# A change to a kernel

A Trainium2 kernel in raw Bass. Each change is traced through the code before it is run; then its result is given, and at the end why.

## The inputs

From the reference program:

~~~python
D_MODEL = 1024
BATCH = 1
SEQ = 1024
DEPTH = 1
ATTN_HEAD_DIM = 64
ATTN_WIDTH = D_MODEL // 2
ATTN_HEADS = ATTN_WIDTH // ATTN_HEAD_DIM
HGRN_EXPAND = 128
HGRN_WIDTH = D_MODEL - ATTN_WIDTH
HGRN_HEADS = HGRN_WIDTH // HGRN_EXPAND
HGRN_HEAD_V = HGRN_WIDTH // HGRN_HEADS
IN_SPLITS = (ATTN_WIDTH, ATTN_WIDTH, ATTN_WIDTH, ATTN_HEADS,
             HGRN_WIDTH, HGRN_WIDTH, HGRN_WIDTH, HGRN_WIDTH)
IN_PROJ_WIDTH = 3 * ATTN_WIDTH + ATTN_HEADS + 4 * HGRN_WIDTH
Q_BLOCK = 128
HGRN_CHUNK = 64
N_GROUPS = 4
EXPERTS_PER_GROUP = 4
N_EXPERTS = N_GROUPS * EXPERTS_PER_GROUP
TOP_K_IN_GROUP = 2
D_EXPERT = D_MODEL // 2
NORM_EPS = 1e-6
kernel_name = "hybrid_fox_hgrn2_hmoe_adaln_layer"
_drawn_inputs = setup_inputs
def setup_inputs(seed: int = 0) -> dict:
    key = jax.random.key(seed)
    ks = jax.random.split(key, 21)
    f32 = jnp.float32
    def nrm(k, shape, s):
        return jax.random.normal(k, shape, f32) * s
    return {
        "x": nrm(ks[0], (BATCH, SEQ, D_MODEL), 1.0),
        "c": nrm(ks[1], (BATCH, D_MODEL), 1.0),
        "w_ada": nrm(ks[2], (DEPTH, D_MODEL, 6 * D_MODEL), D_MODEL ** -0.5),
        "b_ada": nrm(ks[3], (DEPTH, 6 * D_MODEL), 0.02),
        "norm1_g": 1.0 + nrm(ks[4], (DEPTH, D_MODEL), 0.02),
        "w_in": nrm(ks[5], (DEPTH, D_MODEL, IN_PROJ_WIDTH), D_MODEL ** -0.5),
        "b_fox": 1.0 + nrm(ks[6], (DEPTH, ATTN_HEADS), 0.1),
        "q_norm_g": 1.0 + nrm(ks[7], (DEPTH, ATTN_HEAD_DIM), 0.02),
        "k_norm_g": 1.0 + nrm(ks[8], (DEPTH, ATTN_HEAD_DIM), 0.02),
        "attn_out_g": 1.0 + nrm(ks[9], (DEPTH, ATTN_WIDTH), 0.02),
        "hgrn_lb": nrm(ks[10], (DEPTH + 1, HGRN_WIDTH), 1.0),
        "hgrn_out_g": 1.0 + nrm(ks[11], (DEPTH, HGRN_WIDTH), 0.02),
        "w_out": nrm(ks[12], (DEPTH, D_MODEL, D_MODEL), D_MODEL ** -0.5),
        "norm2_g": 1.0 + nrm(ks[13], (DEPTH, D_MODEL), 0.02),
        "w_router_group": nrm(ks[14], (DEPTH, D_MODEL, N_GROUPS), D_MODEL ** -0.5),
        "b_router_group": nrm(ks[15], (DEPTH, N_GROUPS), 0.01),
        "w_router_expert": nrm(ks[16], (DEPTH, D_MODEL, N_EXPERTS), D_MODEL ** -0.5),
        "b_router_expert": nrm(ks[17], (DEPTH, N_EXPERTS), 0.01),
        "w_gate": nrm(ks[18], (DEPTH, N_EXPERTS, D_MODEL, D_EXPERT), D_MODEL ** -0.5),
        "w_up": nrm(ks[19], (DEPTH, N_EXPERTS, D_MODEL, D_EXPERT), D_MODEL ** -0.5),
        "w_down": nrm(ks[20], (DEPTH, N_EXPERTS, D_EXPERT, D_MODEL), D_EXPERT ** -0.5),
    }
def setup_inputs(seed=0):
    import zlib
    import numpy as np
    out = dict(_drawn_inputs(seed))
    spreads = {}
    factors = {'norm1_g': 3.594,
     'q_norm_g': 8.0,
     'k_norm_g': 7.905,
     'attn_out_g': 34.152,
     'hgrn_out_g': 16.491,
     'b_router_group': 64.0,
     'b_router_expert': 64.0,
     'b_fox': 2.854,
     'norm2_g': 8.0}
    for name, (base, spread) in spreads.items():
        noise = np.random.default_rng([zlib.crc32(name.encode()), seed]).standard_normal(out[name].shape)
        drawn = base * np.exp(spread * noise) if base else spread * noise
        out[name] = jnp.asarray(drawn.astype(out[name].dtype))
    for name, factor in factors.items():
        out[name] = (out[name] * factor).astype(out[name].dtype)
    return out
~~~

## The kernel

This version passes the check below. Parts that the changes do not touch are left out, as marked.

~~~python
from contextlib import ExitStack
import concourse.bass as bass
from concourse import mybir
P = 128
D = 1024
KD = D // P
SEQ = 1024
NT = SEQ // P
HALF = 512
AH, DH = 8, 64
AW = AH * DH
AUG = DH + 2
GH, DK = 4, 128
GW = GH * DK
LEVELS = 7
# ... lines 16 to 18 left out
F = 512
KF = F // P
# ... lines 21 to 26 left out
C_AQ, C_AK, C_AV, C_AF = 0, AW, 2 * AW, 3 * AW
C_HQ = 3 * AW + AH
C_HF, C_HI, C_HG = C_HQ + GW, C_HQ + 2 * GW, C_HQ + 3 * GW
# ... lines 30 to 35 left out
ds = bass.ds
class Steps:
    def __init__(self, eng, sem):
        self.eng, self.sem, self.base, self.n = eng, sem, 0, 0
    def did(self, ins):
        ins.then_inc(self.sem, 1)
        self.n += 1
    def done(self):
        self.eng.wait_ge(self.sem, self.base + self.n)
    def then(self, ins):
        self.did(ins)
        self.done()
# ... lines 48 to 50 left out
def wait_alone(eng, sem, value):
    eng.wait_ge(sem, value)
    eng.nop().then_inc(PASSED[0], 1)
PASSED = []
def one(ap, keep=0):
    if len(ap.shape) == 3 + keep:
        return ap.rearrange("p a c t -> p (a c) t" if keep else "p a t -> p (a t)")
    return ap
def over(ap, axis, shape):
    return ap.unsqueeze(axis).broadcast_to(shape)
def build(nc, a):
    with ExitStack() as kernel_memory:
        def keep(name, shape, dt=F32):
            return kernel_memory.enter_context(nc.sbuf_tensor(name, shape, dt))
        PASSED[:] = [kernel_memory.enter_context(nc.semaphore("passed"))]
        ps = kernel_memory.enter_context(nc.psum_tensor("ps", [P, 8, HALF], F32))
        c = {
            "ident": keep("ident", [P, P]),
            "ones": keep("ones", [P, P]),
# ... lines 70 to 75 stand in the diff
            "lg": keep("lg", [P, NT, NR]),
            "brt": keep("brt", [P, NR]),
            "mod": keep("mod", [P, 4, D]),
        }
        with ExitStack() as m:
            for n in ("ao", "ho"):
# ... lines 82 to 88 stand in the diff
            project_out(nc, a, c, ps)
        experts(nc, a, c, ps)
def normalise(nc, a, c, ps):
    with ExitStack() as m:
        def sb(name, shape, dt=F32):
# ... lines 94 to 142 stand in the diff
                v.did(pool.memset(c["ident"][:, :], 0.0))
                v.did(pool.memset(c["ones"][:, :], 1.0))
                pool.memset(c["eps"][:, :], EPS).then_inc(s_eps, 1)
                v.did(pool.memset(c["upto"][:, :], 1.0))
                v.did(pool.memset(c["before"][:, :], 1.0))
                v.then(pool.memset(c["causal"][:, :], 0.0))
                def keep_where(t, op, fill):
                    pool.affine_select(out=t[:, :], in_=t[:, :], compare_op=op, fill=fill, base=0,
                                       pattern=[[1, P]], channel_multiplier=-1).then_inc(s_const, 1)
                keep_where(c["ident"], ALU.not_equal, 1.0)
                keep_where(c["upto"], ALU.is_ge, 0.0)
                keep_where(c["before"], ALU.is_gt, 0.0)
                pool.affine_select(out=c["causal"][:, :], in_=c["causal"][:, :], compare_op=ALU.is_ge, fill=-FAR,
# ... lines 156 to 258 stand in the diff
            return m.enter_context(nc.sbuf_tensor(name, shape, dt))
# ... lines 260 to 266 stand in the diff
        xv = sb("xv", [P, 2, NT, 2 * DK])
        ug = sb("ug", [P, 2, NT, DK])
        kend = sb("kend", [P, SEQ])
# ... lines 270 to 272 left out
        sc = sb("sc", [P, NT, P])
        kx = sb("kx", [P, NT, P])
        st = sb("st", [P, NT, DK])
        masks = sb("masks", [P, LEVELS, P], I32)
        ti, si = sb("ti", [P, P], I32), sb("si", [P, P], I32)
        tf, ge = sb("tf", [P, P]), sb("ge", [P, LEVELS + 1, P])
        reset = sb("reset", [P, SEQ], mybir.dt.bfloat16)
# ... lines 280 to 286 stand in the diff
        s_f, s_lf, s_dk, s_ek, s_ec = (sem(f"h_{n}") for n in ("f", "lf", "dk", "ek", "ec"))
        s_d, s_x, s_l = (sem(f"h_{n}") for n in ("d", "x", "l"))
        s_kend, s_kt, s_kte, s_u, s_st = (sem(f"h_{n}") for n in ("kend", "kt", "kte", "u", "st"))
        s_g, s_ge, s_o, s_os, s_oe, s_qk, s_po = (sem(f"h_{n}") for n in ("g", "ge", "o", "os", "oe", "qk", "po"))
        s_kc = sem("h_kc")
        s_sub, s_raw, s_ss, s_rt = sem("h_sub"), sem("h_raw"), sem("h_ss"), sem("h_rt")
        w_in = a["w_in"][0].rearrange("(k p) n -> p k n", p=P)
        UNITS = 4 + NT
        GR = [0, 2]
        with nc.Block() as block:
            @block.sync
            def _(sp):
                sp.dma_start(lbx[:, :, :], a["hgrn_lb"].rearrange("l (h p) -> p l h", p=P),
                             allow_slow_non_contiguous=True).then_inc(s_k, 16)
                sp.dma_start(gout[:, :], a["hgrn_out_g"][0].partition_broadcast(P)).then_inc(s_k, 16)
                def load_t(h):
# ... lines 303 to 311 stand in the diff
                    load_t(h)
                    sp.wait_ge(s_pj, h * UNITS)
                    load_v(h)
            @block.gpsimd
            def _(pool):
                pool.iota(ti[:, :], [[1, P]], base=0, channel_multiplier=0).then_inc(s_po, 1)
                pool.iota(si[:, :], [[0, P]], base=0, channel_multiplier=1).then_inc(s_po, 1)
                pool.memset(reset[:, :], 1.0).then_inc(s_po, 1)
                pool.wait_ge(s_po, 3)
                pool.memset(reset[:, :].rearrange("p (c t) -> p c t", t=P)[:, :, 0:1], 0.0).then_inc(s_po, 1)
            @block.scalar
            def _(act):
                act.wait_ge(s_k, 32)
                act.wait_ge(s_sub, 1)
                act.activation(lbw[:, :, :], lbw[:, :, :], ACT.Exp).then_inc(s_a, 1)
                def copy_out(u, h, par):
                    act.wait_ge(s_pj, h * UNITS + u + 1)
                    bank = ps[:, 6 + u % 2]
                    if u == 0:
                        act.wait_ge(s_raw, h + 1)
                    if u < 2:
                        act.activation(uf[:, par, u * HALF:(u + 1) * HALF], bank, ACT.Exp,
                                       scale=-1.0).then_inc(s_pje, 1)
                    elif u < 4:
                        b = u - 2
                        act.copy(xq[:, par, b * HALF:(b + 1) * HALF], bank).then_inc(s_e, 1)
                        act.activation(uq[:, par, b * HALF:(b + 1) * HALF], bank, ACT.Exp,
# ... lines 339 to 344 stand in the diff
                    act.wait_ge(s_d, h * LEVELS + l + 1)
                    act.activation(lev[:, l % LB], lev[:, l % LB], ACT.Exp).then_inc(s_x, 1)
                def log_f(h):
                    act.wait_ge(s_f, h + 1)
                    act.activation(kend[:, :], kend[:, :], ACT.Ln).then_inc(s_lf, 1)
# ... lines 350 to 385 left out
                with act.Fori(0, GH - 1) as h:
                    head(h, True)
                head(GH - 1, False)
            @block.vector
            def _(dve):
                dve.wait_ge(s_k, 32)
                v = Steps(dve, s_v)
                v.then(dve.tensor_tensor(lb[:, :], lbx[:, 0], lbx[:, 1], ALU.max))
                dve.tensor_tensor(lbw[:, :, :], lbx[:, :, :], over(lb[:, :], 1, [P, 2, GH]),
                                  ALU.subtract).then_inc(s_sub, 1)
                dve.wait_ge(s_a, 1)
                v.then(dve.tensor_tensor(oml[:, :], lbw[:, 0], lbw[:, 1], ALU.add))
                v.then(dve.reciprocal(oml[:, :], oml[:, :]))
# ... lines 399 to 403 left out
                v.then(dve.tensor_tensor(tf[:, :], tf[:, :], c["before"][:, :], ALU.mult))
# ... lines 405 to 425 left out
                def running_sums(h):
                    cum = one(uf[:, h % 2])
# ... lines 428 to 548 left out
            def _(pe):
                def unit(u, h, ahead):
                    out = ps[:, 6 + u % 2]
                    if u == 0:
# ... lines 553 to 558 stand in the diff
                        if u < 4:
# ... lines 560 to 567 stand in the diff
                    if n == 0:
                        pe.wait_ge(s_kte, 2 * h + 2)
                        pe.wait_ge(s_ge, h * (LEVELS + 1) + 1)
# ... lines 571 to 626 left out
def attention(nc, a, c, ps):
    with ExitStack() as m:
        def sb(name, shape, dt=F32):
            return m.enter_context(nc.sbuf_tensor(name, shape, dt))
        def sem(name):
            return m.enter_context(nc.semaphore(name))
        wq = sb("wq", [P, KD, 3, DH])
        raw = sb("raw", [P, 2, NT, 3 * DH])
        sqr = sb("sqr", [P, NT, 2 * DH])
        qk = sb("qk", [P, NT, 2, AUG])
# ... lines 637 to 643 left out
        ss = sb("ass", [P, NT, 2])
        gqk = sb("gqk", [P, 2, DH])
        gatt = sb("gatt", [P, AW])
        wada = sb("wada2", [P, KD, HALF])
        acc = sb("acc", [P, HALF])
        blank = sb("blank", [P, D])
        brow = sb("brow2", [1, HALF])
        s_k, s_w, s_ada_w = sem("a_k"), sem("a_w"), sem("a_adaw")
        s_pj, s_cp, s_pje, s_norm, s_kt, s_qt, s_qT, s_kT = (
            sem(f"a_{n}") for n in ("pj", "cp", "pje", "norm", "kt", "qt", "qT", "kT"))
        s_s, s_nm, s_p, s_t, s_te0, s_te1, s_pv, s_o1 = (
# ... lines 655 to 660 stand in the diff
        mod = c["mod"][:, :, :].rearrange("p a (b n) -> p (a b) n", n=HALF)
        groups = [[(g, min(4, qi + 1 - 4 * g)) for g in range(qi // 4 + 1)] for qi in range(NT)]
# ... lines 663 to 668 left out
        def copy_group(eng, copy, q, size, h, done):
            eng.wait_ge(s_t, h * NG + q + 2)
            eng.wait_ge(s_pv, h * NT + (tile_of[q - 4] + 1 if q >= 4 else 0) + 1)
            copy(pT[:, q % 4, 0:size].rearrange("p b q -> p (b q)"), ps[:, 4 + q % 2, 0:size * P]).then_inc(done, 1)
# ... lines 673 to 678 stand in the diff
                def head_weights(h):
                    for n, col in enumerate((C_AQ, C_AK, C_AV)):
                        sp.dma_start(wq[:, :, n], w_in[:, :, ds(h * DH + col, DH)]).then_inc(s_w, 16)
                def ada_weights(h):
                    sp.dma_start(wada[:, :, :], w_ada[:, :, ds(h * HALF + 2 * D, HALF)]).then_inc(s_ada_w, 16)
                    sp.dma_start(brow[:, :], a["b_ada"][0:1, ds(h * HALF + 2 * D, HALF)]).then_inc(s_ada_w, 16)
# ... lines 685 to 692 left out
            def _(pool):
                pool.memset(blank[:, :], 0.0).then_inc(s_blank, 1)
                pool.wait_ge(s_blank, 1)
                with pool.Fori(MINT, MAXT) as t:
                    pool.dma_start(a["y_dram"][ds(t * P, P), :], blank[:, :]).then_inc(s_bl, 16)
                v = Steps(pool, s_pool)
                def half(h):
                    v.base, v.n = h * 5, 0
# ... lines 701 to 707 stand in the diff
                    v.then(pool.tensor_tensor(acc[0:1, :], acc[0:1, :], brow[:, :], ALU.add))
                    pool.nop().then_inc(s_acc, 1)
                with pool.Fori(0, AH) as h:
# ... lines 711 to 713 left out
            def _(act):
                def copy_out(i, h, par, bank=7):
                    act.wait_ge(s_pj, h * NT + i + 1)
                    if i == 0 and not (isinstance(h, int) and h == 0):
# ... lines 718 to 726 stand in the diff
                    act.copy(qT[:, b * HALF:(b + 1) * HALF], ps[0:AUG, (7, 0)[b]]).then_inc(s_qT, 1)
                def qk_root(h):
                    act.wait_ge(s_pje, h * 2 * NT + 2 * NT)
                    act.activation(ss[:, :, :], ss[:, :, :], ACT.Sqrt, scale=1.0 / DH, bias=c["eps"][:, :]).then_inc(s_rt, 1)
# ... lines 731 to 733 left out
                def head(h, prev, more):
                    for i in range(NT):
                        act.wait_ge(s_nm, h * NT + i + 1)
                        act.wait_ge(s_t, h * NG + (first[i - 1] if i >= 2 else 0) + 1)
                        act.activation(p[:, i % 2, 0:(i + 1) * P], scores(i)[:, 0:(i + 1) * P], ACT.Exp,
                                       bias=nm[:, i:i + 1], accum_out=rsum[:, i:i + 1]).then_inc(s_p, 1)
# ... lines 740 to 744 left out
                        for n, (g, size) in enumerate(groups[i]):
                            q = first[i] + n
                            if q % 2 == 0:
                                copy_group(act, act.copy, q, size, h, s_te0)
# ... lines 749 to 762 stand in the diff
                head(0, False, True)
                with act.Fori(1, AH - 1) as h:
                    head(h, True, True)
                head(AH - 1, True, False)
                out_root(AH - 1)
# ... lines 768 to 774 stand in the diff
                def norm_a(h):
                    dve.wait_ge(s_cp, h * NT + NT)
                    r = raw[:, h % 2]
                    if len(r.shape) == 4:
                        r = r.rearrange("p a t n -> p (a t) n")
                    dve.wait_ge(s_rt, h + 1)
# ... lines 781 to 784 left out
                    v.did(dve.tensor_copy(qk[:, :, 0, DH:DH + 1], c["cum"][:, :, ds(h, 1)]))
                    v.did(dve.tensor_copy(qk[:, :, 1, DH + 1:DH + 2], c["ncum"][:, :, ds(h, 1)]))
# ... lines 787 to 853 left out
            def _(pe):
# ... lines 855 to 902 left out
                def turn_q(b, h):
                    for i in range(4):
                        last = pe.transpose(ps[0:AUG, (7, 0)[b], i * P:(i + 1) * P], qk[:, 4 * b + i, 0], c["ident"][:, :])
                    last.then_inc(s_qt, 1)
                def project_next(i, h):
                    if i == 0:
# ... lines 909 to 915 stand in the diff
                    pe.wait_ge(s_qT, 2 * h + 2)
                    score(0, h)
                    ada(h)
                    for i in range(NT):
                        if i == 0:
                            score(1, h)
                        if more:
                            for j in PROJECT[i][:1]:
# ... lines 924 to 926 left out
                        if more and i == NT - 1:
                            pe.wait_ge(s_norm, h + 2)
# ... lines 929 to 935 stand in the diff
                            for j in PROJECT[i][1:]:
                                project_next(j, h)
# ... lines 938 to 942 left out
                    values(NT - 1, h)
                pe.wait_ge(s_w, 48)
# ... lines 945 to 956 stand in the diff
                head(0, True)
                with pe.Fori(1, AH - 1) as h:
                    head(h, True)
                head(AH - 1, False)
PROJECT = [(0, 1), (2, 3), (4, 5), (6,), (7,), (), (), ()]
A_STEPS = 19
def project_out(nc, a, c, ps):
    with ExitStack() as m:
        def sb(name, shape, dt=F32):
            return m.enter_context(nc.sbuf_tensor(name, shape, dt))
        def sem(name):
            return m.enter_context(nc.semaphore(name))
        wo = sb("wo", [P, KD, D])
        cat, catT = sb("cat", [P, D]), sb("catT", [P, KD, P])
        xt, x1, sq, h2 = sb("oxt", [P, D]), sb("x1", [P, D]), sb("osqr", [P, D]), sb("h2", [P, D])
        h2T = sb("h2T", [P, KD, P])
        g2 = sb("g2", [P, D])
        wr = sb("wr", [P, KD, NR])
        ss, rs = sb("oss2", [P, 1]), sb("ors", [P, 1])
        s_wo, s_k, s_x, s_cat, s_ct, s_cte, s_mm = (sem(f"o_{n}") for n in ("wo", "k", "x", "cat", "ct", "cte", "mm"))
        s_x1, s_sq, s_h2, s_st, s_ht, s_hte, s_r, s_re, s_v, s_y, s_c0 = (
            sem(f"o_{n}") for n in ("x1", "sq", "h2", "st", "ht", "hte", "r", "re", "v", "y", "c0"))
        s_rt = sem("o_rt")
        x3 = a["x"].rearrange("b s d -> (b s) d")
        with nc.Block() as block:
            @block.sync
            def _(sp):
                sp.dma_start(wo[:, :, :], a["w_out"][0].rearrange("(k p) n -> p k n", p=P)).then_inc(s_wo, 16)
                sp.dma_start(wr[:, :, 0:G], a["w_router_group"][0].rearrange("(k p) n -> p k n", p=P)).then_inc(s_k, 16)
                sp.dma_start(wr[:, :, G:NR], a["w_router_expert"][0].rearrange("(k p) n -> p k n", p=P)).then_inc(s_k, 16)
                sp.dma_start(g2[:, :], a["norm2_g"][0].partition_broadcast(P)).then_inc(s_k, 16)
# ... lines 988 to 1011 left out
            def _(act):
# ... lines 1013 to 1018 left out
                def h_out(i):
                    for b in range(2):
                        act.wait_ge(s_ht, 2 * i + b + 1)
                        act.wait_ge(s_r, i + 1)
                        act.copy(h2T[:, 4 * b:4 * b + 4].rearrange("p k t -> p (k t)"), ps[:, 4 + b]).then_inc(s_hte, 1)
                def square(i):
                    act.wait_ge(s_x1, i + 1)
                    act.activation(sq[:, :], x1[:, :], ACT.Square, accum_out=ss[:, :]).then_inc(s_sq, 1)
                    act.wait_ge(s_sq, i + 1)
                    act.activation(rs[:, :], ss[:, :], ACT.Sqrt, scale=1.0 / D, bias=c["eps"][:, :]).then_inc(s_rt, 1)
# ... lines 1029 to 1039 left out
            def _(dve):
# ... lines 1041 to 1048 left out
                def tile(i, first):
# ... lines 1050 to 1053 left out
                    for b in range(2):
                        dve.wait_ge(s_mm, 2 * i + b + 1)
                        cols = slice(b * HALF, (b + 1) * HALF)
# ... lines 1057 to 1073 left out
            def _(pe):
# ... lines 1075 to 1083 left out
                def product(i):
                    pe.wait_ge(s_cte, 2 * i + 2)
                    if not (isinstance(i, int) and i == 0):
                        pe.wait_ge(s_y, i)
                    for b in range(2):
                        for k in range(KD):
                            last = pe.matmul(ps[:, 2 + b], catT[:, k], wo[:, k, b * HALF:(b + 1) * HALF],
                                             start=(k == 0), stop=(k == KD - 1))
                        last.then_inc(s_mm, 1)
# ... lines 1093 to 1122 left out
def experts(nc, a, c, ps):
    with ExitStack() as m:
        def sb(name, shape, dt=F32):
            return m.enter_context(nc.sbuf_tensor(name, shape, dt))
        def sem(name):
            return m.enter_context(nc.semaphore(name))
        slot = sb("slot", [P, 2, NT], I32)
        wts = sb("wts", [P, 2, NT])
        raw = [sb("raw_g", [P, KD, F]), sb("raw_u", [P, KD, F]), sb("raw_d", [P, KF, D])]
# ... lines 1132 to 1267 left out
                    v.then(dve.tensor_tensor_scan(inc[:, :], c["ones"][:, 0:NE], nt_[:, :], 0.0, ALU.mult, ALU.add))
                    v.did(dve.tensor_tensor_scan(prk[:, :], c["ones"][:, 0:NE], has[:, :], 0.0, ALU.mult, ALU.add))
# ... lines 1270 to 1284 left out
                    v.then(dve.tensor_tensor_scan(enf[:, :], c["ones"][:, 0:TS], ef[:, :], 0.0, ALU.mult, ALU.add))
# ... lines 1286 to 1314 left out
        with ExitStack() as t_:
            def tb(name, shape, dt=F32):
                return t_.enter_context(nc.sbuf_tensor(name, shape, dt))
# ... lines 1318 to 1323 left out
            (s_rows, s_gat, s_xt, s_xh, s_xl, s_gmm, s_umm, s_dmm, s_sil, s_act, s_at, s_ah, s_al, s_y0, s_y1, s_yst) = (
                t_.enter_context(nc.semaphore(f"t_{n}")) for n in
# ... lines 1326 to 1460 left out
                    def product(out, xs, k, part, cols, first, last_):
                        (h_, l_), wh, wl = xs, high[part][:, k, cols], low[part][:, k, cols]
                        pe.matmul(out, h_[:, k], wh, start=first, stop=False)
                        pe.matmul(out, h_[:, k], wl, start=False, stop=False)
                        return pe.matmul(out, l_[:, k], wh, start=False, stop=last_)
# ... lines 1466 to 1509 left out
        with ExitStack() as t_:
            def tb(name, shape, dt=F32):
                return t_.enter_context(nc.sbuf_tensor(name, shape, dt))
            y1, y2, xo, ro = (tb(n, [P, 2, D]) for n in ("cy1", "cy2", "cx", "cr"))
            s_y1, s_y1b, s_x, s_xb, s_v, s_out, s_done, s_ro = (
                t_.enter_context(nc.semaphore(f"c_{n}")) for n in ("y1", "y1b", "x", "xb", "v", "out", "done", "ro"))
# ... lines 1516 to 1575 left out
~~~

## The check

Each version is built for the chip and then run in the instruction-level simulator with its race detector on. The run must end, and the outputs must be finite and agree with the reference within bounds. A version can fail by a data race, a semaphore race, a deadlock, NaN or inf, wrong values, a read of memory that it has not written, or a refusal by the build. The simulator fills memory that was never written with NaN and refuses most reads of bytes that still belong to an earlier tile.

## Change 1, to the kernel above

~~~diff
--- before.py
+++ after.py
@@ -70,6 +70,8 @@
             "upto": keep("upto", [P, P]),
             "before": keep("before", [P, P]),
             "causal": keep("causal", [P, P]),
+            "scol": keep("scol", [P, KD]),
+            "z": keep("z", [P, NT, AH]),
             "cum": keep("cum", [P, NT, AH]),
             "ncum": keep("ncum", [P, NT, AH]),
             "eps": keep("eps", [P, 1]),
@@ -82,7 +84,6 @@
                 c[n] = m.enter_context(nc.sbuf_tensor(n, [P, NT, AW], F32))
             with ExitStack() as mh:
                 c["hT"] = mh.enter_context(nc.sbuf_tensor("hT", [P, KD, SEQ], F32))
-                c["csil"] = mh.enter_context(nc.sbuf_tensor("csil", [P, KD, P], F32))
                 normalise(nc, a, c, ps)
                 hgrn(nc, a, c, ps)
                 attention(nc, a, c, ps)
@@ -94,49 +95,38 @@
             return m.enter_context(nc.sbuf_tensor(name, shape, dt))
         def sem(name):
             return m.enter_context(nc.semaphore(name))
-        ccol, cexp, crec = (sb(n, [P, KD]) for n in ("ccol", "cexp", "crec"))
-        wada = sb("wada1", [P, 2, KD, HALF])
-        brow = sb("brow1", [1, 2, HALF])
-        g1 = sb("g1", [P, D])
-        sh = sb("sh", [P, 2, D])
-        xt = sb("xt", [P, 2, D])
+        ccol, cexp = sb("ccol", [P, KD]), sb("cexp", [P, KD])
+        csil = sb("csil", [P, KD, P])
+        wada = sb("wada1", [P, 4, KD, HALF])
+        xt = sb("xt", [P, NT, D])
         sq = sb("sq", [P, D])
-        h = sb("h", [P, D])
+        h = sb("h", [P, 2, D])
+        row = sb("row", [P, 4, HALF])
         ss, rs = sb("ss", [P, NT]), sb("rs", [P, NT])
-        waf = sb("waf", [P, KD, AH])
-        bfox = sb("bfox", [P, AH])
-        z, mn, ab, pre = (sb(n, [P, NT, AH]) for n in ("z", "mn", "ab", "pre"))
-        lf = sb("lf", [P, NT, AH])
-        s_c, s_g, s_w, s_w2, s_x, s_x2, s_af = (sem(f"n_{n}") for n in ("c", "g", "w", "w2", "x", "x2", "af"))
-        s_const, s_csil, s_row = (sem(f"n_{n}") for n in ("const", "csil", "row"))
-        s_sq, s_h, s_tr, s_ev = (sem(f"n_{n}") for n in ("sq", "h", "tr", "ev"))
-        s_cexp, s_v, s_z, s_ab, s_lf, s_cum, s_free, s_pool = (
-            sem(f"n_{n}") for n in ("cexp", "v", "z", "ab", "lf", "cum", "free", "pool"))
-        s_a, s_eps, s_rt = sem("n_a"), sem("n_eps"), sem("n_rt")
+        bg = sb("bg", [3 * KD, P])
+        bgT = sb("bgT", [P, 3 * KD])
+        col = sb("col", [P, 2 * KD])
+        s_c, s_bg, s_const, s_csil, s_eps = (sem(f"n_{n}") for n in ("c", "bg", "const", "csil", "eps"))
+        s_w, s_x = [sem(f"n_w{n}") for n in range(2)], [sem(f"n_x{n}") for n in range(2)]
+        s_cexp, s_v, s_sq, s_rt, s_h, s_tr, s_ev0, s_ev1 = (
+            sem(f"n_{n}") for n in ("cexp", "v", "sq", "rt", "h", "tr", "ev0", "ev1"))
+        s_row, s_rc, s_rt4, s_bt, s_bte, s_col, s_out, s_pool = (
+            sem(f"n_{n}") for n in ("row", "rc", "rt4", "bt", "bte", "col", "out", "pool"))
         x3 = a["x"].rearrange("b (t p) d -> (b t) p d", p=P)
         w_ada = a["w_ada"][0].rearrange("(p k) n -> p k n", k=KD)
-        w_in = a["w_in"][0].rearrange("(k p) n -> p k n", p=P)
-        w_sem = [s_w, s_w2]
-        x_sem = [s_x, s_x2]
+        order = (0, 2, 1, 3)
         with nc.Block() as block:
             @block.sync
             def _(sp):
                 sp.dma_start(ccol[:, :], a["c"][0].rearrange("(p k) -> p k", k=KD)).then_inc(s_c, 16)
-                for r in range(2):
-                    sp.dma_start(wada[:, r], w_ada[:, :, r * HALF:(r + 1) * HALF]).then_inc(w_sem[r], 16)
-                    sp.dma_start(brow[:, r], a["b_ada"][0:1, r * HALF:(r + 1) * HALF]).then_inc(w_sem[r], 16)
+                sp.dma_start(bg[0:2 * KD, :], a["b_ada"][0, 0:2 * D].rearrange("(k p) -> k p", p=P)).then_inc(s_bg, 16)
+                sp.dma_start(bg[2 * KD:, :], a["norm1_g"][0].rearrange("(k p) -> k p", p=P)).then_inc(s_bg, 16)
                 for i in range(2):
-                    sp.dma_start(xt[:, i], x3[i]).then_inc(x_sem[i], 16)
-                sp.dma_start(g1[:, :], a["norm1_g"][0].partition_broadcast(P)).then_inc(s_g, 16)
-                for r in range(2, 4):
-                    sp.wait_ge(s_row, r - 1)
-                    sp.dma_start(wada[:, r % 2], w_ada[:, :, r * HALF:(r + 1) * HALF]).then_inc(w_sem[r % 2], 16)
-                    sp.dma_start(brow[:, r % 2], a["b_ada"][0:1, r * HALF:(r + 1) * HALF]).then_inc(w_sem[r % 2], 16)
-                sp.dma_start(waf[:, :, :], w_in[:, :, C_AF:C_AF + AH]).then_inc(s_af, 16)
-                sp.dma_start(bfox[:, :], a["b_fox"][0].partition_broadcast(P)).then_inc(s_af, 16)
-                for i in range(2, NT):
-                    sp.wait_ge(s_free, i - 1)
-                    sp.dma_start(xt[:, i % 2], x3[i]).then_inc(x_sem[i % 2], 16)
+                    sp.dma_start(xt[:, i], x3[i]).then_inc(s_x[i % 2], 16)
+                for n, r in enumerate(order):
+                    sp.dma_start(wada[:, r], w_ada[:, :, r * HALF:(r + 1) * HALF]).then_inc(s_w[n % 2], 16)
+                    for i in range(2 + 2 * n, min(NT, 4 + 2 * n)):
+                        sp.dma_start(xt[:, i], x3[i]).then_inc(s_x[i % 2], 16)
             @block.gpsimd
             def _(pool):
                 v = Steps(pool, s_pool)
@@ -156,103 +146,126 @@
                                    base=0, pattern=[[-1, P]], channel_multiplier=1).then_inc(s_const, 1)
             @block.scalar
             def _(act):
+                def h_out(i):
+                    act.wait_ge(s_tr, 2 * i + 1)
+                    act.copy(c["hT"][:, 0:4, i * P:(i + 1) * P],
+                             ps[:, 4 + 2 * (i % 2)].rearrange("p (k t) -> p k t", t=P)).then_inc(s_ev0, 1)
                 act.wait_ge(s_c, 16)
                 act.activation(cexp[:, :], ccol[:, :], ACT.Exp, scale=-1.0).then_inc(s_cexp, 1)
+                act.wait_ge(s_eps, 1)
                 for i in range(NT):
-                    act.wait_ge(x_sem[i % 2], 16 * (i // 2 + 1))
+                    act.wait_ge(s_x[i % 2], 16 * (i // 2) + 16)
                     if i:
                         act.wait_ge(s_sq, i)
-                    act.activation(sq[:, :], xt[:, i % 2], ACT.Square, accum_out=ss[:, i:i + 1]).then_inc(s_sq, 1)
+                    act.activation(sq[:, :], xt[:, i], ACT.Square, accum_out=ss[:, i:i + 1]).then_inc(s_sq, 1)
                     act.wait_ge(s_sq, i + 1)
-                    act.wait_ge(s_eps, 1)
                     act.activation(rs[:, i:i + 1], ss[:, i:i + 1], ACT.Sqrt, scale=1.0 / D,
                                    bias=c["eps"][:, :]).then_inc(s_rt, 1)
                     if i:
-                        for b in range(2):
-                            act.wait_ge(s_tr, 2 * i - 1 + b)
-                            act.copy(c["hT"][:, 4 * b:4 * b + 4, (i - 1) * P:i * P],
-                                     ps[:, 4 + b].rearrange("p (k t) -> p k t", t=P)).then_inc(s_ev, 1)
-                for b in range(2):
-                    act.wait_ge(s_tr, 2 * NT - 1 + b)
-                    act.copy(c["hT"][:, 4 * b:4 * b + 4, (NT - 1) * P:],
-                             ps[:, 4 + b].rearrange("p (k t) -> p k t", t=P)).then_inc(s_ev, 1)
-                act.wait_ge(s_ab, 1)
-                act.activation(ab[:, :, :], ab[:, :, :], ACT.Exp, scale=-1.0).then_inc(s_a, 1)
-                act.wait_ge(s_a, 1)
-                act.activation(ab[:, :, :], ab[:, :, :], ACT.Ln, bias=1.0).then_inc(s_lf, 1)
+                        h_out(i - 1)
+                h_out(NT - 1)
+                act.wait_ge(s_ev0, NT)
+                act.wait_ge(s_ev1, NT)
+                for n in range(2):
+                    act.wait_ge(s_col, n + 1)
+                    for k in range(4 * n + 1, 4 * n + 4, 2):
+                        act.activation(c["hT"][:, k], c["hT"][:, k], ACT.Identity, scale=col[:, KD + k:KD + k + 1],
+                                       bias=col[:, k:k + 1]).then_inc(s_out, 1)
+                act.wait_ge(s_out, 4)
             @block.vector
             def _(dve):
                 v = Steps(dve, s_v)
                 dve.wait_ge(s_cexp, 1)
-                v.then(dve.tensor_scalar(crec[:, :], cexp[:, :], 1.0, None, ALU.add))
-                v.then(dve.reciprocal(crec[:, :], crec[:, :]))
-                v.then(dve.tensor_tensor(crec[:, :], crec[:, :], ccol[:, :], ALU.mult))
-                dve.tensor_copy(c["csil"][:, :, :], over(crec[:, :], 2, [P, KD, P])).then_inc(s_csil, 1)
-                for r in range(4):
-                    dve.wait_ge(s_row, r + 1)
-                    v.did(dve.tensor_copy(sh[:, r // 2, (r % 2) * HALF:(r % 2 + 1) * HALF], ps[:, r % 2]))
-                dve.wait_ge(s_g, 16)
-                v.done()
-                v.then(dve.scalar_tensor_tensor(sh[:, 1], sh[:, 1], 1.0, g1[:, :], ALU.add, ALU.mult))
+                v.then(dve.tensor_scalar(cexp[:, :], cexp[:, :], 1.0, None, ALU.add))
+                v.then(dve.reciprocal(cexp[:, :], cexp[:, :]))
+                v.then(dve.tensor_tensor(c["scol"][:, :], cexp[:, :], ccol[:, :], ALU.mult))
+                dve.tensor_copy(csil[:, :, :], over(c["scol"][:, :], 2, [P, KD, P])).then_inc(s_csil, 1)
+                def h_out(i):
+                    dve.wait_ge(s_tr, 2 * i + 2)
+                    dve.tensor_copy(c["hT"][:, 4:8, i * P:(i + 1) * P],
+                                    ps[:, 5 + 2 * (i % 2)].rearrange("p (k t) -> p k t", t=P)).then_inc(s_ev1, 1)
+                def row_out(n):
+                    dve.wait_ge(s_row, n + 1)
+                    dve.tensor_copy(row[:, order[n]], ps[:, n % 2]).then_inc(s_rc, 1)
                 for i in range(NT):
                     dve.wait_ge(s_rt, i + 1)
                     v.then(dve.reciprocal(rs[:, i:i + 1], rs[:, i:i + 1]))
+                    if i >= 2:
+                        dve.wait_ge(s_tr, 2 * i - 2)
+                    dve.tensor_scalar(h[:, i % 2], xt[:, i], rs[:, i:i + 1], None, ALU.mult).then_inc(s_h, 1)
                     if i:
-                        dve.wait_ge(s_tr, 2 * i)
-                    dve.scalar_tensor_tensor(h[:, :], xt[:, i % 2], rs[:, i:i + 1], sh[:, 1],
-                                             ALU.mult, ALU.mult).then_inc(s_free, 1)
-                    dve.wait_ge(s_free, i + 1)
-                    dve.tensor_tensor(h[:, :], h[:, :], sh[:, 0], ALU.add).then_inc(s_h, 1)
-                dve.wait_ge(s_af, 32)
-                dve.wait_ge(s_z, 1)
-                v.then(dve.tensor_tensor(z[:, :, :], ps[:, 6, 0:NT * AH].rearrange("p (t h) -> p t h", h=AH),
-                                         over(bfox[:, :], 1, [P, NT, AH]), ALU.add))
-                v.did(dve.tensor_scalar(mn[:, :, :], z[:, :, :], 0.0, None, ALU.min))
-                dve.scalar_tensor_tensor(ab[:, :, :], z[:, :, :], -1.0, z[:, :, :], ALU.mult, ALU.max).then_inc(s_ab, 1)
-                dve.wait_ge(s_lf, 1)
-                v.done()
-                v.did(dve.memset(pre[:, 0, :], 0.0))
-                v.then(dve.tensor_tensor(lf[:, :, :], mn[:, :, :], ab[:, :, :], ALU.subtract))
-                for i in range(1, NT):
-                    v.then(dve.tensor_tensor(pre[:, i], pre[:, i - 1], lf[:, i - 1], ALU.add))
-                dve.nop().then_inc(s_cum, 1)
-                dve.wait_ge(s_z, 2)
-                cm = ps[:, 7, 0:NT * AH].rearrange("p (t h) -> p t h", h=AH)
-                v.did(dve.tensor_copy(c["cum"][:, :, :], cm))
-                v.then(dve.tensor_scalar(c["ncum"][:, :, :], cm, -1.0, None, ALU.mult))
+                        h_out(i - 1)
+                    if i == ADA_AT[0]:
+                        row_out(0)
+                    if i == ADA_AT[1]:
+                        row_out(1)
+                h_out(NT - 1)
+                dve.wait_ge(s_bt, 1)
+                dve.tensor_copy(bgT[:, :], ps[:, 4, 0:3 * KD]).then_inc(s_bte, 1)
+                dve.wait_ge(s_bte, 1)
+                def columns(n):
+                    dve.wait_ge(s_rt4, 2 * n + 2)
+                    turned = ps[:, 2:4].rearrange("p b (k t) -> p b k t", t=P)
+                    sh, sc = (slice(o + 4 * n, o + 4 * n + 4) for o in (0, KD))
+                    v.did(dve.tensor_tensor(col[:, sh].unsqueeze(2), turned[:, 0, :, 0:1], bgT[:, sh].unsqueeze(2), ALU.add))
+                    v.then(dve.tensor_tensor(col[:, sc].unsqueeze(2), turned[:, 1, :, 0:1], bgT[:, sc].unsqueeze(2), ALU.add))
+                    v.then(dve.scalar_tensor_tensor(col[:, sc], col[:, sc], 1.0, bgT[:, 2 * KD + 4 * n:2 * KD + 4 * n + 4],
+                                                    ALU.add, ALU.mult))
+                    dve.nop().then_inc(s_col, 1)
+                def modulate(n):
+                    for k in range(4 * n, 4 * n + 4, 2):
+                        v.did(dve.tensor_scalar(c["hT"][:, k], c["hT"][:, k], col[:, KD + k:KD + k + 1],
+                                                col[:, k:k + 1], ALU.mult, ALU.add))
+                dve.wait_ge(s_ev0, NT)
+                dve.wait_ge(s_ev1, NT)
+                columns(0)
+                row_out(2)
+                modulate(0)
+                row_out(3)
+                columns(1)
+                modulate(1)
             @block.tensor
             def _(pe):
+                def product(n):
+                    r = order[n]
+                    pe.wait_ge(s_w[n % 2], 16 * (n // 2) + 16)
+                    if n >= 2:
+                        pe.wait_ge(s_rc, n - 1)
+                    for k in range(KD):
+                        last = pe.matmul(ps[:, n % 2], csil[:, k], wada[:, r, k], start=(k == 0), stop=(k == KD - 1))
+                    last.then_inc(s_row, 1)
+                def turn_row(n):
+                    pe.wait_ge(s_rc, n + 1)
+                    if n >= 2:
+                        pe.wait_ge(s_col, 1)
+                    for k in range(4):
+                        last = pe.transpose(ps[:, 2 + n % 2, k * P:(k + 1) * P], row[:, order[n], k * P:(k + 1) * P],
+                                            c["ident"][:, :])
+                    last.then_inc(s_rt4, 1)
                 pe.wait_ge(s_const, 4)
                 pe.wait_ge(s_csil, 1)
-                for r in range(4):
-                    pe.wait_ge(w_sem[r % 2], 32 * (r // 2 + 1))
-                    if r >= 2:
-                        pe.wait_ge(s_v, 3 + r - 1)
-                    for k in range(KD):
-                        pe.matmul(ps[:, r % 2], c["csil"][:, k], wada[:, r % 2, k], start=(k == 0), stop=False)
-                    pe.matmul(ps[:, r % 2], c["ones"][0:1, :], brow[0:1, r % 2], start=False,
-                              stop=True).then_inc(s_row, 1)
                 for i in range(NT):
                     pe.wait_ge(s_h, i + 1)
                     for b in range(2):
-                        if i:
-                            pe.wait_ge(s_ev, 2 * i - 1 + b)
+                        if i >= 2:
+                            pe.wait_ge((s_ev0, s_ev1)[b], i - 1)
                         for k in range(4):
-                            last = pe.transpose(ps[:, 4 + b, k * P:(k + 1) * P],
-                                                h[:, (4 * b + k) * P:(4 * b + k + 1) * P], c["ident"][:, :])
+                            last = pe.transpose(ps[:, 4 + 2 * (i % 2) + b, k * P:(k + 1) * P],
+                                                h[:, i % 2, (4 * b + k) * P:(4 * b + k + 1) * P], c["ident"][:, :])
                         last.then_inc(s_tr, 1)
-                pe.wait_ge(s_ev, 2 * NT)
-                pe.wait_ge(s_af, 32)
-                for i in range(NT):
-                    for k in range(KD):
-                        last = pe.matmul(ps[:, 6, i * AH:(i + 1) * AH], c["hT"][:, k, i * P:(i + 1) * P],
-                                         waf[:, k], start=(k == 0), stop=(k == KD - 1))
-                last.then_inc(s_z, 1)
-                pe.wait_ge(s_cum, 1)
-                pe.matmul(ps[:, 7, 0:NT * AH], c["upto"][:, :], lf[:, :, :].rearrange("p t h -> p (t h)"),
-                          start=True, stop=False)
-                pe.matmul(ps[:, 7, 0:NT * AH], c["ones"][:, :], pre[:, :, :].rearrange("p t h -> p (t h)"),
-                          start=False, stop=True).then_inc(s_z, 1)
+                    for n in range(2):
+                        if i == ADA_AT[n]:
+                            product(n)
+                pe.wait_ge(s_ev0, NT - 1)
+                pe.wait_ge(s_bg, 32)
+                pe.transpose(ps[:, 4, 0:3 * KD], bg[:, :], c["ident"][0:3 * KD, 0:3 * KD]).then_inc(s_bt, 1)
+                turn_row(0)
+                turn_row(1)
+                product(2)
+                product(3)
+                turn_row(2)
+                turn_row(3)
+ADA_AT = (3, 6)
 def hgrn(nc, a, c, ps):
     with ExitStack() as m:
         def sb(name, shape, dt=F32):
@@ -260,7 +273,7 @@
         def sem(name):
             return m.enter_context(nc.semaphore(name))
         wt = sb("wt", [P, KD, 2, DK])
-        wv = sb("wv", [P, KD, 2, DK])
+        wv = sb("wv", [P, KD, 2 * DK + AH])
         uf = sb("uf", [P, 2, SEQ])
         uq = sb("uq", [P, 2, SEQ])
         xq = sb("xq", [P, 2, SEQ])
@@ -280,7 +293,7 @@
         lbx, lbw, lb, oml = sb("lbx", [P, 2, GH]), sb("lbw", [P, 2, GH]), sb("lb", [P, GH]), sb("oml", [P, GH])
         gout = sb("gout", [P, GW])
         ss, rs = sb("hss", [P, NT]), sb("hrs", [P, NT])
-        s_wt, s_wv, s_k = sem("h_wt"), sem("h_wv"), sem("h_k")
+        s_wt, s_wv, s_wf, s_k = sem("h_wt"), sem("h_wv"), sem("h_wf"), sem("h_k")
         s_pj, s_pje = sem("h_pj"), sem("h_pje")
         s_tri, s_e = sem("h_tri"), sem("h_e")
         s_v, s_a, s_ka = sem("h_v"), sem("h_a"), sem("h_ka")
@@ -303,9 +316,10 @@
                     sp.dma_start(wt[:, :, 0], w_in[:, :, ds(h * DK + C_HF, DK)]).then_inc(s_wt, 16)
                     sp.dma_start(wt[:, :, 1], w_in[:, :, ds(h * DK + C_HQ, DK)]).then_inc(s_wt, 16)
                 def load_v(h):
-                    sp.dma_start(wv[:, :, 0], w_in[:, :, ds(h * DK + C_HI, DK)]).then_inc(s_wv, 16)
-                    sp.dma_start(wv[:, :, 1], w_in[:, :, ds(h * DK + C_HG, DK)]).then_inc(s_wv, 16)
+                    sp.dma_start(wv[:, :, 0:DK], w_in[:, :, ds(h * DK + C_HI, DK)]).then_inc(s_wv, 16)
+                    sp.dma_start(wv[:, :, DK:2 * DK], w_in[:, :, ds(h * DK + C_HG, DK)]).then_inc(s_wv, 16)
                 load_t(0)
+                sp.dma_start(wv[:, :, 2 * DK:], w_in[:, :, C_AF:C_AF + AH]).then_inc(s_wf, 16)
                 load_v(0)
                 with sp.Fori(1, GH) as h:
                     sp.wait_ge(s_pj, h * UNITS - UNITS + 4)
@@ -339,6 +353,8 @@
                                        scale=-1.0).then_inc(s_pje, 1)
                     else:
                         act.copy(xv[:, par, u - 4], bank[:, 0:2 * DK]).then_inc(s_e, 1)
+                        if isinstance(h, int):
+                            act.copy(c["z"][:, u - 4], bank[:, 2 * DK:2 * DK + AH])
                         act.activation(ug[:, par, u - 4], bank[:, DK:2 * DK], ACT.Exp,
                                        scale=-1.0).then_inc(s_pje, 1)
                 def factor(l, h):
@@ -553,6 +569,9 @@
                         pe.wait_ge(s_wt, h * 32 + 32 * ahead + 32)
                     if u == 4:
                         pe.wait_ge(s_wv, h * 32 + 32 * ahead + 32)
+                        if not ahead:
+                            pe.wait_ge(s_wf, 16)
+                    width = 2 * DK if ahead else 2 * DK + AH
                     if ahead or u >= 2:
                         pe.wait_ge(s_pje, h * UNITS + (ahead * UNITS + u - 1))
                     for k in range(KD):
@@ -560,8 +579,7 @@
                             last = pe.matmul(out, wt[:, k, u // 2], c["hT"][:, k, (u % 2) * HALF:(u % 2 + 1) * HALF],
                                              start=(k == 0), stop=(k == KD - 1))
                         else:
-                            last = pe.matmul(out[:, 0:2 * DK], c["hT"][:, k, (u - 4) * P:(u - 3) * P],
-                                             wv[:, k].rearrange("p a b -> p (a b)"),
+                            last = pe.matmul(out[:, 0:width], c["hT"][:, k, (u - 4) * P:(u - 3) * P], wv[:, k, 0:width],
                                              start=(k == 0), stop=(k == KD - 1))
                     last.then_inc(s_pj, 1)
                 def gram(n, h):
@@ -655,6 +673,10 @@
             sem(f"a_{n}") for n in ("s", "nm", "p", "t", "te0", "te1", "pv", "o1"))
         s_acc, s_ada, s_adae, s_v, s_pool = (sem(f"a_{n}") for n in ("acc", "ada", "adae", "v", "pool"))
         s_blank, s_bl = sem("a_blank"), sem("a_bl")
+        s_ab, s_lf, s_cum, s_cs = (sem(f"a_{n}") for n in ("ab", "lf", "cum", "cs"))
+        bfox = sb("bfox", [P, AH])
+        z = c["z"]
+        mn, ab, pre, lf = (sb(n, [P, NT, AH]) for n in ("mn", "ab", "pre", "lf"))
         s_rt, s_oss, s_ort = sem("a_rt"), sem("a_oss"), sem("a_ort")
         w_in = a["w_in"][0].rearrange("(k p) n -> p k n", p=P)
         w_ada = a["w_ada"][0].rearrange("(p k) n -> p k n", k=KD)
@@ -673,6 +695,7 @@
         with nc.Block() as block:
             @block.sync
             def _(sp):
+                sp.dma_start(bfox[:, :], a["b_fox"][0].partition_broadcast(P)).then_inc(s_k, 16)
                 sp.dma_start(gqk[:, 0], a["q_norm_g"][0].partition_broadcast(P)).then_inc(s_k, 16)
                 sp.dma_start(gqk[:, 1], a["k_norm_g"][0].partition_broadcast(P)).then_inc(s_k, 16)
                 sp.dma_start(gatt[:, :], a["attn_out_g"][0].partition_broadcast(P)).then_inc(s_k, 16)
@@ -701,7 +724,7 @@
                     pool.wait_ge(s_ada_w, 32 * h + 32)
                     pool.wait_ge(s_ada, h + 1)
                     v.then(pool.tensor_tensor(wada[:, :, :], wada[:, :, :],
-                                              c["csil"][:, :, 0:1].broadcast_to([P, KD, HALF]), ALU.mult))
+                                              over(c["scol"][:, :], 2, [P, KD, HALF]), ALU.mult))
                     v.then(pool.tensor_tensor(wada[:, 0:4], wada[:, 0:4], wada[:, 4:8], ALU.add))
                     v.then(pool.tensor_tensor(wada[:, 0:2], wada[:, 0:2], wada[:, 2:4], ALU.add))
                     v.then(pool.tensor_tensor(acc[:, :], wada[:, 0], wada[:, 1], ALU.add))
@@ -718,9 +741,11 @@
                         act.wait_ge(s_pv, (h - 1) * NT + 1)
                         act.wait_ge(s_norm, h)
                     act.copy(raw[:, par, i], ps[:, bank, 0:3 * DH]).then_inc(s_cp, 1)
+                def square(i, h, par):
+                    wait_alone(act, s_cp, h * NT + i + 1)
                     for n in range(2):
                         cols = slice(n * DH, (n + 1) * DH)
-                        act.activation(sqr[:, i, cols], ps[:, bank, cols], ACT.Square,
+                        act.activation(sqr[:, i, cols], one(raw[:, par], 1)[:, i, cols], ACT.Square,
                                        accum_out=ss[:, i, n:n + 1]).then_inc(s_pje, 1)
                 def q_out(b, h):
                     act.wait_ge(s_qt, 2 * h + b + 1)
@@ -749,14 +774,21 @@
                         if more:
                             for j in PROJECT[i][1:]:
                                 copy_out(j, h + 1, (h + 1) % 2)
+                            for j in PROJECT[i]:
+                                square(j, h + 1, (h + 1) % 2)
                             if i == 4:
                                 qk_root(h + 1)
                         if prev and i == 3:
                             out_root(h - 1)
                     if more:
                         q_out(1, h + 1)
+                act.wait_ge(s_ab, 1)
+                act.activation(ab[:, :, :], ab[:, :, :], ACT.Exp, scale=-1.0).then_inc(s_lf, 1)
+                act.wait_ge(s_lf, 1)
+                act.activation(ab[:, :, :], ab[:, :, :], ACT.Ln, bias=1.0).then_inc(s_lf, 1)
                 for i in range(NT):
                     copy_out(i, 0, 0, 7 - i % 2)
+                    square(i, 0, 0)
                 qk_root(0)
                 for b in range(2):
                     q_out(b, 0)
@@ -768,7 +800,21 @@
             @block.vector
             def _(dve):
                 v = Steps(dve, s_v)
-                dve.wait_ge(s_k, 48)
+                dve.wait_ge(s_k, 64)
+                v.then(dve.tensor_tensor(z[:, :, :], z[:, :, :], over(bfox[:, :], 1, [P, NT, AH]), ALU.add))
+                v.did(dve.tensor_scalar(mn[:, :, :], z[:, :, :], 0.0, None, ALU.min))
+                dve.scalar_tensor_tensor(ab[:, :, :], z[:, :, :], -1.0, z[:, :, :], ALU.mult, ALU.max).then_inc(s_ab, 1)
+                dve.wait_ge(s_lf, 2)
+                v.done()
+                v.did(dve.memset(pre[:, 0, :], 0.0))
+                v.then(dve.tensor_tensor(lf[:, :, :], mn[:, :, :], ab[:, :, :], ALU.subtract))
+                for i in range(1, NT):
+                    v.then(dve.tensor_tensor(pre[:, i], pre[:, i - 1], lf[:, i - 1], ALU.add))
+                dve.nop().then_inc(s_cum, 1)
+                dve.wait_ge(s_cs, 1)
+                cm = ps[:, 5, 0:NT * AH].rearrange("p (t h) -> p t h", h=AH)
+                v.did(dve.tensor_copy(c["cum"][:, :, :], cm))
+                v.did(dve.tensor_scalar(c["ncum"][:, :, :], cm, -1.0, None, ALU.mult))
                 v.did(dve.memset(qk[:, :, 0, AUG - 1:AUG], 1.0))
                 v.did(dve.memset(qk[:, :, 1, AUG - 2:AUG - 1], 1.0))
                 v.then(dve.scalar_tensor_tensor(gqk[:, 1], gqk[:, 0], DH ** -0.5, gqk[:, 1], ALU.mult, ALU.mult))
@@ -909,7 +955,6 @@
                         pe.wait_ge(s_w, 48 * h + 96)
                         pe.wait_ge(s_adae, h + 1)
                     pe.wait_ge(s_cp, h * NT + NT + i)
-                    pe.wait_ge(s_pje, 2 * h * NT + 2 * NT + 2 * i)
                     project(i, h + 1)
                 def head(h, more):
                     pe.wait_ge(s_kT, 2 * h + 2)
@@ -929,7 +974,6 @@
                             pe.wait_ge(s_p, h * NT + i + 1)
                             turn_k(h + 1)
                             pe.wait_ge(s_cp, h * NT + 2 * NT)
-                            pe.wait_ge(s_pje, 2 * h * NT + 4 * NT)
                             turn_q(0, h + 1)
                         turn(i, h)
                         if more:
@@ -945,12 +989,15 @@
                 for i in range(NT):
                     if i >= 2:
                         pe.wait_ge(s_cp, i - 1)
-                        pe.wait_ge(s_pje, 2 * i - 2)
                     project(i, 0, 7 - i % 2)
+                pe.wait_ge(s_cum, 1)
+                pe.matmul(ps[:, 5, 0:NT * AH], c["upto"][:, :], lf[:, :, :].rearrange("p t h -> p (t h)"),
+                          start=True, stop=False)
+                pe.matmul(ps[:, 5, 0:NT * AH], c["ones"][:, :], pre[:, :, :].rearrange("p t h -> p (t h)"),
+                          start=False, stop=True).then_inc(s_cs, 1)
                 pe.wait_ge(s_norm, 1)
                 turn_k(0)
                 pe.wait_ge(s_cp, NT)
-                pe.wait_ge(s_pje, 2 * NT)
                 turn_q(0, 0)
                 pe.wait_ge(s_kT, 1)
                 turn_q(1, 0)
~~~

### Trace

1. Hunks in order.
- Constants: `scol` [P,KD] and `z` [P,NT,AH] added; `csil` leaves the shared scope.
- normalise: `wada` has 4 slots, `xt` 8, `h` 2; new `row`, `bg`, `bgT`, `col`. Semaphores `s_w[2]`, `s_x[2]`, `s_ev0/1`, `s_rc`, `s_rt4`, `s_bt`, `s_col`, `s_out`. Banks 0-1 hold products, 2-3 turned rows, 4-7 tile transposes; the gate work leaves.
- hgrn: `wv` becomes [P,KD,2*DK+AH], `s_wf` is new, and ACT copies 8 extra columns to `z`.
- attention: gate work with `bfox`, `mn`, `ab`, `pre`, `lf` and bank 5; pool reads `scol`; `square` reads `raw`, not PSUM; PE `s_pje` waits removed.

2. Space in normalise, per partition. Local: wada 65536, xt 32768, csil 4096, sq 4096, h 8192, row 8192, bg 512, bgT 96, col 64, ss and rs 64, ccol and cexp 64, total 123680. Shared: five matrices 2560, scol 32, z, cum and ncum 768, eps 4, lg 640, brt 80, mod 16384, total 20468. ao and ho 32768, hT 32768. The sum is 209684 against about 208 KiB, so about 3,100 bytes remain and it fits.

3. Are the x loads ordered with their waits? The sync queue issues `xt[:, 0]` on `s_x[0]` and `xt[:, 1]` on `s_x[1]`. After weights n=0 it issues tiles 2 and 3; after n=1, tiles 4 and 5; after n=2, tiles 6 and 7. No `sp.wait_ge` remains in this block. Tiles 0, 2, 4 and 6 therefore all add 16 to `s_x[0]` and can be in flight together. ACT waits `s_x[i % 2] >= 16 * (i // 2) + 16`: 16 for tile 0, 32 for tile 2, 64 for tile 6. Per-engine increments of tile 2 can raise `s_x[0]` to 16 while part of tile 0 is missing. The old code had `sp.wait_ge(s_free, i - 1)` before reusing a slot, which kept one load per semaphore in flight. The question is whether queue order covers it. The Trainium skill's page on DMA bandwidth and descriptors says completion is not FIFO per issuing engine, and that two DMAs in flight sharing one semaphore let a wait for the earlier one pass too early. Distinct destination slots protect the bytes from overwriting, but not the meaning of the count. This one stays open as a fault: the wait for 16 can be met by different increments.

4. The weights follow the same form. n=0 loads r=0 on `s_w[0]`, n=1 loads r=2 on `s_w[1]`, n=2 loads r=1 on `s_w[0]`, n=3 loads r=3 on `s_w[1]`. Product(0) waits `s_w[0] >= 16`, product(2) waits 32. Nothing makes the n=2 load wait for n=0 to land. Previously `sp.wait_ge(s_row, r - 1)` stood there, and the two DMAs per semaphore were awaited by their full 32. The new partial wait has the same fault as step 3.

5. Tile pipeline. For i=2 DVE waits `s_tr >= 2`, the two transposes of tile 0, before rewriting h[0]; for i=7 it waits 12, which is tile 5. PE for i=2 waits each `s_ev >= 1`, the copies of tile 0 from banks 4 and 5; for i=7 it waits 6, tile 5. ACT takes the even half at `s_tr >= 2i+1`, DVE the odd half at 2i+2. The banks are separate, and counts agree.

6. Bias turn. PE waits `s_ev0 >= 7`, so tile 6 has left bank 4, then turns bg [24,128] with a [24,24] identity. Tile 7 uses banks 6 and 7. DVE reads bank 4 after `s_bt`, and its own wait on `s_bte` covers bgT.

7. Rows. Could a cycle arise? At i=3 PE turns tile 3, then product(0); DVE gave h(3) before `row_out(0)`. At i=6 likewise. Then turn_row(0) and (1) fill banks 2 and 3; `columns(0)` waits `s_rt4 >= 2` and signals `s_col`. Product(2) waits `s_rc >= 1`, product(3) waits 2. turn_row(2) waits `s_rc >= 3` and `s_col >= 1`, after DVE read banks 2-3. `columns(1)` waits 4. No cycle appears.

8. Modulation. DVE takes k=0,2,4,6 and ACT 1,3,5,7, both after `s_ev0` and `s_ev1` reach 8. Disjoint slices. DVE ends with unawaited `v.did`; hgrn reads `hT` after the block's end, whose emitted form is not printed, so no finding rests on it.

9. hgrn. Only the lead-in units are called with h an integer, as the loop runs `with act.Fori(0, GH - 1)` and the last head takes no more. With ahead false, width is 264 and `s_wf >= 16` covers the eight columns. 264 fp32 fit one bank. The `z` copy has no increment, but the following activation carries `s_pje` on the same strict FIFO queue, as the `xv` copy's bank release already relies on. Later units use width 256 and leave `z` alone.

10. attention. `s_k` receives four loads, awaited in full at 64. `z`, `mn`, `ab` go through `v.then` and `s_ab`; ACT raises `s_lf` to 1, waits, then to 2; DVE waits 2. `pre` and `lf` are complete before `s_cum`. PE reaches that wait after the projections, which need the head weights and ACT copies, and of DVE's signals ACT needs only `s_ab` for them. DVE then waits `s_cs`. No cycle. Bank 5 is free at that point. Whether the omitted head code sets `v.base` from a constant or from the count cannot be told; the lead-in now makes 16 steps instead of 3.

11. `square` waits `s_cp` for its own tile, then reads `raw[:, par]` through `one(..., 1)`, giving [P,NT,192] in both forms. Since the PSUM read is gone, `s_cp` alone guards banks 7 and 0, so removing the `s_pje` waits is sound. `norm_a` keeps `s_rt`, which follows the squares. `scol` is written before `csil` and broadcasts to [P,KD,HALF].

12. Weighing: steps 3 and 4 show ambiguous partial waits on shared DMA semaphores, met in the first block and present on every build, whatever the timing. Reads of `xt` or `wada` bytes not yet landed are the consequence, but the cause is the semaphore. The remaining risks, the block end and an unseen `v.base`, come later and are unproved. The forecast is a semaphore race at the loads of normalise.

Verdict before the run: it fails with a semaphore race (chance of passing: 17 in 100).

### Result

The version failed with a semaphore race.

~~~text
SemaphoreRace: Activation (I-90) waits for semaphore $108 n_x0 >= 16, which can be met by SP (I-55) (incremented it to 16) and also by SP (I-61) (incremented it to 48): on hardware the wait may pass after either.
~~~

## Why change 1 failed

Another version passed the same check. Against the failing version (the hunks that bear on the fault; 8 others are left out):

~~~diff
--- before.py
+++ after.py
@@ -107,12 +107,12 @@
         bgT = sb("bgT", [P, 3 * KD])
         col = sb("col", [P, 2 * KD])
         s_c, s_bg, s_const, s_csil, s_eps = (sem(f"n_{n}") for n in ("c", "bg", "const", "csil", "eps"))
-        s_w, s_x = [sem(f"n_w{n}") for n in range(2)], [sem(f"n_x{n}") for n in range(2)]
+        s_w, s_x = [sem(f"n_w{r}") for r in range(4)], [sem(f"n_x{i}") for i in range(NT // 2)]
         s_cexp, s_v, s_sq, s_rt, s_h, s_tr, s_ev0, s_ev1 = (
             sem(f"n_{n}") for n in ("cexp", "v", "sq", "rt", "h", "tr", "ev0", "ev1"))
-        s_row, s_rc, s_rt4, s_bt, s_bte, s_col, s_out, s_pool = (
-            sem(f"n_{n}") for n in ("row", "rc", "rt4", "bt", "bte", "col", "out", "pool"))
-        x3 = a["x"].rearrange("b (t p) d -> (b t) p d", p=P)
+        s_row, s_rc, s_rt4, s_bt, s_col, s_pool = (
+            sem(f"n_{n}") for n in ("row", "rc", "rt4", "bt", "col", "pool"))
+        pairs = a["x"][0].rearrange("(j t p) d -> j p t d", t=2, p=P)
         w_ada = a["w_ada"][0].rearrange("(p k) n -> p k n", k=KD)
         order = (0, 2, 1, 3)
         with nc.Block() as block:
@@ -121,12 +121,9 @@
                 sp.dma_start(ccol[:, :], a["c"][0].rearrange("(p k) -> p k", k=KD)).then_inc(s_c, 16)
                 sp.dma_start(bg[0:2 * KD, :], a["b_ada"][0, 0:2 * D].rearrange("(k p) -> k p", p=P)).then_inc(s_bg, 16)
                 sp.dma_start(bg[2 * KD:, :], a["norm1_g"][0].rearrange("(k p) -> k p", p=P)).then_inc(s_bg, 16)
-                for i in range(2):
-                    sp.dma_start(xt[:, i], x3[i]).then_inc(s_x[i % 2], 16)
                 for n, r in enumerate(order):
-                    sp.dma_start(wada[:, r], w_ada[:, :, r * HALF:(r + 1) * HALF]).then_inc(s_w[n % 2], 16)
-                    for i in range(2 + 2 * n, min(NT, 4 + 2 * n)):
-                        sp.dma_start(xt[:, i], x3[i]).then_inc(s_x[i % 2], 16)
+                    sp.dma_start(xt[:, 2 * n:2 * n + 2], pairs[n]).then_inc(s_x[n], 16)
+                    sp.dma_start(wada[:, r], w_ada[:, :, r * HALF:(r + 1) * HALF]).then_inc(s_w[r], 16)
             @block.gpsimd
             def _(pool):
                 v = Steps(pool, s_pool)
@@ -154,7 +151,7 @@
                 act.activation(cexp[:, :], ccol[:, :], ACT.Exp, scale=-1.0).then_inc(s_cexp, 1)
                 act.wait_ge(s_eps, 1)
                 for i in range(NT):
-                    act.wait_ge(s_x[i % 2], 16 * (i // 2) + 16)
+                    act.wait_ge(s_x[i // 2], 16)
                     if i:
                         act.wait_ge(s_sq, i)
                     act.activation(sq[:, :], xt[:, i], ACT.Square, accum_out=ss[:, i:i + 1]).then_inc(s_sq, 1)
@@ -228,7 +223,7 @@
             def _(pe):
                 def product(n):
                     r = order[n]
-                    pe.wait_ge(s_w[n % 2], 16 * (n // 2) + 16)
+                    pe.wait_ge(s_w[r], 16)
                     if n >= 2:
                         pe.wait_ge(s_rc, n - 1)
                     for k in range(KD):
~~~

The message names `n_x0`, which is `s_x[0]`. After the change the sync queue issues tiles 0, 2, 4 and 6 on it through `then_inc(s_x[i % 2], 16)`, with no wait between them. Their totals are 16, 32, 48 and 64. By that count I-55 is likely tile 0 and I-61 likely tile 4, the increment to 48. Activation's first wait on it, `act.wait_ge(s_x[i % 2], 16 * (i // 2) + 16)` with i = 0, asks for 16, although the later loads may already be adding to the count.

The passing kernel also shared `x_sem[i % 2]`, but `sp.wait_ge(s_free, i - 1)` held tile i until tile i - 2 had been consumed.

The message states that the wait may pass after either increment. The Trainium skill's page on DMA bandwidth and descriptors gives the reason: completion is not FIFO per issuing engine, and when two DMAs in flight share one semaphore, a wait for the earlier one can pass before its data has landed. The page goes further than the message, since engine increments of several loads can mix to make up 16.

The repair cures this. Four `s_x` semaphores each receive one paired load, `pairs[n]`, and are awaited by `act.wait_ge(s_x[i // 2], 16)`. `s_w[r]` gives each weight load its own.

A chip could be harmed (not run): `ACT.Square` could read parts of `xt[:, 0]` that have not landed.

The trace in hindsight. The forecast was right. Step 3 decided it: no wait between loads, totals up to 64, and distinct slots that do not save the meaning of the count. Step 4's second fault, on `s_w[0]`, is real in the code; the passing version does not have it.

Step 10 is false in "`z`, `mn`, `ab` go through `v.then` and `s_ab`": `mn` uses `v.did`, closed by the later `v.done()`. Step 11 is false in "guards banks 7 and 0": the removed waits stood before writes to bank 7 and, in the lead-in's `7 - i % 2`, bank 6.

Step 9 rests partly on left-out head code. The failure settles neither step 8's block end nor step 10's `v.base`. Whether the other version keeps the final `v.did` and the 16 steps is not shown, because 8 of its hunks are left out.

To carry over. When a change prefetches DMA loads into separate buffers and drops the slot-reuse wait, check whether several loads now in flight share a semaphore that a consumer awaits at less than their combined total.
